# A change to a kernel

A Trainium2 kernel in raw Bass. Each change is traced through the code before it is run; then its result is given, and at the end why.

## The inputs

From the reference program:

~~~python
D_MODEL = 1024
BATCH = 1
SEQ = 512
DEPTH = 1
GRID_W = 64
CTX_LEN = 256
RMS_EPS = 1e-6
D_MIX = 2 * D_MODEL
HEAD_DIM = 64
SSD_WIDTH = D_MIX // 2
SSD_HEADS = SSD_WIDTH // HEAD_DIM
SSD_GROUPS = 4
SSD_HPG = SSD_HEADS // SSD_GROUPS
SSD_STATE = 128
SSD_CONV = 5
SSD_CHUNK = 128
SSD_CONV_DIM = SSD_WIDTH + 2 * SSD_GROUPS * SSD_STATE
HY_WIDTH = D_MIX - SSD_WIDTH
HY_HEADS = HY_WIDTH // HEAD_DIM
HY_ORDER = 2
HY_SHORT = 3
HY_EMB = 33
HY_BANDS = (HY_EMB - 1) // 2
HY_HIDDEN = 64
HY_TARGET = 1e-2
HY_FAST_DECAY = 0.3
HY_SLOW_DECAY = 1.5
HY_MAX_DECAY = math.log(HY_TARGET) / HY_FAST_DECAY
HY_MIN_DECAY = math.log(HY_TARGET) / HY_SLOW_DECAY
PEER_HEADS = 8
PEER_KEYS = 128
PEER_EXPERTS = PEER_KEYS * PEER_KEYS
PEER_TOPK = 16
PEER_DKEY = 256
PEER_BLOCK = 128
OFF_XBC = SSD_WIDTH
OFF_DT = OFF_XBC + SSD_CONV_DIM
OFF_HY = OFF_DT + 2 * SSD_HEADS
D_IN_PROJ = OFF_HY + (HY_ORDER + 1) * HY_WIDTH
DEPTH_2 = 2
ROPE_THETA = 10000.0
Q_BLOCK = 128
MLA_HEADS = 8
def setup_inputs(seed=0):
    out = dict(first_inputs(seed))
    for name, value in second_inputs(seed + 1).items():
        if name != "x":
            out[name + "_2"] = value
    return out
def setup_inputs(seed=0):
    import zlib
    import numpy as np
    out = dict(_drawn_inputs(seed))
    spreads = {}
    factors = {'ctx': 3.095,
     'norm1': 2.821,
     'ssd_conv_b': 3.69,
     'ssd_d': 8.0,
     'ssd_norm': 4.584,
     'hy_b1': 3.011,
     'hy_norm': 4.807,
     'final_norm': 2.749,
     'ctx_2': 3.59,
     'b_mod_2': 8.0,
     'ln1_g_2': 11.782,
     'ln1_b_2': 12.63,
     'ln2_g_2': 11.363,
     'ln2_b_2': 13.233,
     'ffn_conv_b_2': 38.386,
     'mla_q_norm_2': 8.0,
     'mla_w_qb_2': 7.876,
     'mla_kv_norm_2': 8.0,
     'mla_w_kvb_2': 2.805,
     'swa_sink_2': 64.0,
     'diff_lam_q1_2': 2.905,
     'diff_lam_k1_2': 5.572,
     'diff_lam_q2_2': 8.0,
     'diff_lam_k2_2': 8.0,
     'diff_subln_g_2': 64.0}
    for name, (base, spread) in spreads.items():
        noise = np.random.default_rng([zlib.crc32(name.encode()), seed]).standard_normal(out[name].shape)
        drawn = base * np.exp(spread * noise) if base else spread * noise
        out[name] = jnp.asarray(drawn.astype(out[name].dtype))
    for name, factor in factors.items():
        out[name] = (out[name] * factor).astype(out[name].dtype)
    return out
~~~

## The kernel

This version passes the check below. Parts that the changes do not touch are left out, as marked.

~~~python
import math
from contextlib import ExitStack
import numpy as np
import concourse.bass as bass
from concourse import mybir
F = mybir.dt.float32
FR = mybir.dt.float32r
U32 = mybir.dt.uint32
ALU = mybir.AluOpType
AF = mybir.ActivationFunctionType
AX = mybir.AxisListType.X
EPS = 1e-6
# ... lines 13 to 25 left out
SEG2, SEG1 = [(0, 512), (512, 768)], [(0, 512)]
def v3(ap, b):
    return ap.rearrange("p (a b) -> p a b", b=b)
def v4(ap, b, c):
    return ap.rearrange("p (a b c) -> p a b c", b=b, c=c)
def bc(ap, axis, shape):
    return ap.unsqueeze(axis).to_broadcast(shape)
# ... lines 33 to 35 left out
    def up(self, *name):
        self.n += 1
        if name:
            self.name(*name)
        return self.sem, 1
# ... lines 41 to 43 left out
    def at(self, *name):
        return self.sem, 1 if self.table is None else self.table[name]
    def now(self):
        return self.sem, self.n
# ... lines 48 to 50 left out
    def up(self):
        self.n += 16
        return self.sem, 16
    def at(self, nth=1):
        return self.sem, 16 * nth
# ... lines 56 to 58 left out
    def wait_ge(self, *counts):
        for c in counts:
            if c is None:
                continue
            if isinstance(c, list):
                self.wait_ge(*c)
                continue
            sem, n = c
            if n > self.had.get(id(sem), 0):
                self.had[id(sem)] = n
                self.e.wait_ge(sem, n)
class Blank:
    def then_inc(self, sem, n):
        return self
# ... lines 73 to 79 left out
        self.nc, self.size, self.offset, self.at, self.names = nc, size, offset, 0, {}
    def take(self, name, n, dtype=F):
        self.at += -self.at % 8
        a, self.at = self.at, self.at + n
        assert self.at <= self.size, (name, self.at, self.size)
        key = f"{name}_{a}_{n}"
        if key not in self.names:
# ... lines 87 to 92 left out
        self.ap, self.table, self.use, self.user, self.prev, self.ends, self.at = ap, table, {}, [None] * 8, {}, {}, {}
# ... lines 94 to 98 left out
        self.at[among] = (i + n) % len(among)
        ids = among[i:i + n]
        assert ids[-1] - ids[0] == n - 1 and name not in self.use, name
        self.use[name] = ids
# ... lines 103 to 106 left out
    def of(self, name):
        ids = self.use[name]
        return self.ap[:, 512 * ids[0]:512 * (ids[-1] + 1)]
# ... lines 110 to 113 left out
    def over(self, name, *counts):
        self.ends.setdefault(name, []).extend(counts)
class Ring:
# ... lines 117 to 120 left out
    def of(self, name, cols=None):
        i = self.place[name]
        s, w, parts = i % self.n, self.order[i][2], self.order[i][3]
        return self.ap[0:parts, 1024 * s:1024 * s + w]
    def at(self, name):
        i = self.place[name]
        return self.sems[i % self.n], 16 * (i // self.n + 1)
    def over(self, name, *counts):
        assert name not in self.ends
        self.ends[name] = counts
    def load(self, sp, last=None):
        while self.next < len(self.order) and (last is None or self.next <= self.place[last]):
            name, src, w, parts = self.order[self.next]
# ... lines 134 to 179 left out
def project(k, pe, name, x, segs, M=128, each=None):
# ... lines 181 to 183 left out
        bank = k.B.take((name, s))
# ... lines 185 to 191 left out
def project_abreast(k, pe, names, x, segs, each, among=(0, 1, 2, 3, 4, 5, 6, 7)):
    for n in names:
        pe.wait_ge(k.W.split(n))
        for s in range(len(segs)):
            k.B.take((n, s), 1, among)
            pe.wait_ge(k.B.free((n, s)))
    for q in range(8):
        qs = slice(128 * q, 128 * q + 128)
        pe.wait_ge(each(q))
        for n in names:
            hi, lo = k.W.pair(n)
            for s, (a, b) in enumerate(segs):
                i = trio(pe.e, k.B.of((n, s))[:, 0:b - a], (hi[:, qs], lo[:, qs]), x(q, s), q == 0, q == 7)
                if q == 7:
                    i.then_inc(*k.P.up(n, s))
    for n in names:
        k.P.name("used", n)
SECONDS = (1, 3, 5, 7)
def second_made(k, key, q):
    return k.G.at(key, "f", q) if q in SECONDS else k.V.at(key, "f", q)
# ... lines 212 to 215 left out
def tensor_columns(k, pe, key, sources, n, w, among=(0, 1, 2, 3, 4, 5, 6, 7)):
    bank = k.B.take((key, "col"), 1, among)
    pe.wait_ge(k.B.free((key, "col")))
    for i2, (x, ready) in enumerate(sources):
# ... lines 220 to 223 left out
def tensor_along(k, pe, key, segs, among=(0, 1, 2, 3, 4, 5, 6, 7)):
    for s in range(len(segs)):
        k.B.take((key, "rb", s), 1, among)
        pe.wait_ge(k.B.free((key, "rb", s)))
    for s, (a, b) in enumerate(segs):
        bank = k.B.of((key, "rb", s))
        pe.wait_ge(k.V.at(key, "r"))
        for c in range(a // 128, b // 128):
            i = mm(pe.e, bank[:, 128 * c - a:128 * c - a + 128], k.r8[:, c:c + 1].to_broadcast([128, 128]), k.sq["ident"])
        i.then_inc(*k.P.up(key, "rb", s))
# ... lines 234 to 251 left out
    m.at = k.base
# ... lines 253 to 265 left out
    m.at = sprev
    k.ch, k.cl = [m.rounded("ch", 256) for _ in range(8)], [m.rounded("cl", 256) for _ in range(8)]
    k.raws, k.accs = [m.take("raw", 776) for _ in range(2)], [m.take("acc", 768) for _ in range(2)]
    m.at = k.rest
    k.f3 = v3(m.take("xin", 4096), 512)
    m.at = k.base
    k.c3 = v3(m.take("cin", 2048), 256)
    m.at = at_xl
    k.sqt, k.rstd1 = [m.take("sq1", 768) for _ in range(2)], m.take("rstd1", 768)
    m.at = at_BT
    k.mrow = m.take("mrow", 2048)
    k.wdt = [m.rounded("wdt", 256) for _ in range(2)]
    m.at = at_small
# ... lines 279 to 288 left out
def tensor_inproj(k, pe):
    e, P, V, A, B, R = pe.e, k.P, k.V, k.A, k.B, k.R
    pe.wait_ge(k.consts)
    for s, n in enumerate((512, 256)):
        bank = B.take(("ms1", s))
# ... lines 294 to 307 left out
    bank = B.take("modT")
# ... lines 309 to 315 left out
    def turned(j):
        lat = k.sil[j % 2] if j < 8 else k.B3[:, j - 8, :]
        bank = B.take(("xT", j), 2)
        pe.wait_ge(A.at("silu1", j), B.free(("xT", j)))
        for q in range(6):
            src = lat[:, 128 * q:128 * q + 128] if q < 4 else k.sil[j % 2][:, 128 * q:128 * q + 128]
# ... lines 322 to 325 left out
        bank = B.take(("wdt", s))
# ... lines 327 to 349 left out
    e, P, V, A, B, R = dv.e, k.P, k.V, k.A, k.B, k.R
    dv.wait_ge(k.consts)
    for s, (lo, hi, src, g, xh, xo) in enumerate(k.inputs1):
# ... lines 353 to 369 left out
    for s, (lo, hi, src, g, xh, xo) in enumerate(k.inputs1):
# ... lines 371 to 382 left out
        bank = B.of(("xT", j))
# ... lines 384 to 457 left out
def scalar_inproj(k, ac):
    e, P, V, A, B, R, W = ac.e, k.P, k.V, k.A, k.B, k.R, k.W
    ac.wait_ge(k.consts)
    W.hi(ac, ("win", 0))
    for s, (lo, hi, src, g, xh, xo) in enumerate(k.inputs1):
# ... lines 463 to 474 left out
    for q in range(4):
        ac.wait_ge(P.at("mod0", 7, 1))
        e.copy(k.mrow[0:2, 512 * q:512 * q + 512], B.of(("mod0", q))[0:2, :]).then_inc(*A.up("mrow", q))
        B.over(("mod0", q), A.now())
    for s, (lo, hi, src, g, xh, xo) in enumerate(k.inputs1):
        for j in range(8):
            ac.wait_ge(V.at("norm1", s, j), V.at("gain1"))
            x = src[:, j, :]
            e.activation(x, x, AF.Identity, scale=g[:, j:j + 1], bias=k.mod1[:, j, s:s + 1]).then_inc(*A.up())
            ac.wait_ge(A.now())
            e.copy(xh[j], x).then_inc(*A.up("f1", s, j))
# ... lines 486 to 491 left out
    for j in range(16):
        raw, acc, si = k.raws[j % 2], k.accs[j % 2], k.sil[j % 2]
        if j == 0:
            ac.wait_ge(k.R.at("wdt"))
            e.copy(k.wdt[0], k.R.of("wdt")).then_inc(*A.up("hi", "wdt"))
        W.hi(ac, ("win", 8 + j))
        if j == 3:
            x, ex, s, q, p, dt, a, AA = k.dtp
            ac.wait_ge(V.at("dtabs"))
            e.activation(ex, ex, AF.Exp, scale=-1.0).then_inc(*A.up("dtexp"))
            e.activation(AA[:, 0:32], k.row["alog"], AF.Exp).then_inc(*A.up("alog"))
        for s, (off, n) in enumerate(((2, 512), (518, 256))[:2 if j < 12 else 1]):
            ac.wait_ge(P.at(("win", 8 + j), s), V.at("conv1", j - 2) if j > 1 else k.G.at("raw1", j))
            e.copy(raw[:, off:off + n], B.of((("win", 8 + j), s))[:, 0:n]).then_inc(*A.up())
# ... lines 506 to 525 left out
    e, W, G = po.e, k.W, k.G
# ... lines 527 to 541 left out
    m.at = k.rest
# ... lines 543 to 546 left out
    m.at = k.rest + 6656
# ... lines 548 to 550 left out
    m.at = k.rest + 7424
# ... lines 552 to 554 left out
    for at in (5120, 7424):
        m.at = k.rest + at
        k.xws.append(m.take("xw", 1024))
SIX = (0, 1, 2, 3, 4, 5)
ORDERS = ((0, (4, 5, 0, 1, 2)), (1, (5, 4, 3, 2, 1)))
MASKS = [("le", "gt", "le"), ("ge", "lt", "ge")]
def tensor_ssd(k, pe):
    e, P, V, A, G, B, S = pe.e, k.P, k.V, k.A, k.G, k.B, k.sq
# ... lines 563 to 572 left out
    for c in range(4):
        cs = slice(128 * c, 128 * c + 128)
        bank = B.take(("CB", c), 1, SIX)
# ... lines 576 to 604 left out
        for i2 in range(2):
            bank = B.take(("yT", c, i2), 1, SIX)
            pe.wait_ge(B.free(("yT", c, i2)))
# ... lines 608 to 610 left out
            i.then_inc(*P.up("yT", c, i2))
    P.name("end", "ssd2")
def vector_ssd(k, dv):
    e, P, V, A, G, B, S = dv.e, k.P, k.V, k.A, k.G, k.B, k.sq
    E5, Sp = k.E5, k.Sp
    everyone(k, dv, "inproj")
    for d, order in ORDERS:
        prev, cur = None, (0 if d == 0 else 3)
        for st, c in enumerate(order):
# ... lines 620 to 628 left out
            else:
                dv.wait_ge(V.now())
                e.tensor_tensor(v3(dst, 64), v3(Sp[:, d, prev, :], 64), bc(E5[:, 2, d, c], 2, [128, 16, 64]), ALU.mult).then_inc(*V.up())
# ... lines 632 to 637 left out
    for c in range(4):
        cs, y = slice(128 * c, 128 * c + 128), k.ys[c % 2]
        bank = B.of(("CB", c))
        dv.wait_ge(P.at("CB", c))
        for d in range(2):
            e.tensor_tensor(v3(k.CB[d], 128), v3(bank, 128), bc(S[MASKS[d][0]], 1, [128, 4, 128]), ALU.mult).then_inc(*V.up())
        B.over(("CB", c), V.now())
        dv.wait_ge(P.at("off", c, 0), c > 1 and P.at("yT", c - 2, 1) or None)
        e.tensor_tensor(v3(y, 64), v3(B.of(("off", c, 0)), 64), bc(E5[:, 0, 0, c], 2, [128, 16, 64]), ALU.mult).then_inc(*V.up())
        B.over(("off", c, 0), V.now())
        dv.wait_ge(P.at("off", c, 1))
        e.tensor_tensor(v3(tmp, 64), v3(B.of(("off", c, 1)), 64), bc(E5[:, 0, 1, c], 2, [128, 16, 64]), ALU.mult).then_inc(*V.up())
# ... lines 650 to 653 left out
        e.tensor_tensor(v3(tmp, 64), v3(k.xl3[:, c, :], 64), bc(k.row["dskip"], 2, [128, 16, 64]), ALU.mult).then_inc(*V.up())
        dv.wait_ge(V.now())
        e.tensor_tensor(y, y, tmp, ALU.add).then_inc(*V.up())
        for g in range(4):
            for d in range(2):
                M = k.M[2 * (g % 2) + d]
                dv.wait_ge(A.at("M", c, g, d))
                e.tensor_tensor(v3(M, 128), v3(M, 128), bc(k.CB[d][:, 128 * g:128 * g + 128], 1, [128, 4, 128]), ALU.mult).then_inc(*V.up("M", c, g, d))
# ... lines 662 to 664 left out
        for i2 in range(2):
            z = k.z3[:, 4 * i2:4 * i2 + 4, cs]
            dv.wait_ge(P.at("yT", c, i2))
            e.tensor_tensor(z, z, v3(B.of(("yT", c, i2)), 128), ALU.mult).then_inc(*V.up())
# ... lines 669 to 671 left out
    e, P, V, A, B = ac.e, k.P, k.V, k.A, k.B
# ... lines 673 to 682 left out
def pool_ssd(k, po):
    e, P, V, A, G, S = po.e, k.P, k.V, k.A, k.G, k.sq
    n = 0
    for d, order in ORDERS:
        po.wait_ge(V.at("wd", d), V.at("xT", 7))
        for st, c in enumerate(order):
# ... lines 689 to 691 left out
            e.tensor_tensor(v3(xw, 64), v3(xs, 64), bc(k.wd4[:, d, c], 2, [128, 16, 64]), ALU.mult).then_inc(*G.up("xw", d, st))
# ... lines 693 to 695 left out
    for c in range(4):
        po.wait_ge(P.at("yb", c - 1, 3) if c else None)
        for d in range(2):
            e.tensor_tensor(v3(k.xd[d], 64), v3(k.xl3[:, c, :], 64), bc(k.dt[:, c, 16 * d:16 * d + 16], 2, [128, 16, 64]), ALU.mult).then_inc(*G.up("xd", c, d))
# ... lines 700 to 706 left out
def tensor_means(k, pe, key, n, sq, place, rows, among=(0, 1, 2, 3, 4, 5, 6, 7)):
    bank = k.B.take((key, "ms"), 1, among)
# ... lines 709 to 722 left out
def tensor_back(k, pe, key, g, w, out, among=(0, 1, 2, 3, 4, 5, 6, 7)):
    bank = k.B.take((key, "back", g), 1, among)
# ... lines 725 to 728 left out
    m.at = k.base + 12288
    k.v, k.x1, k.x2 = (v3(m.take(n, 4096), 512) for n in ("hv", "hx1", "hx2"))
    k.dft1, k.dft2, k.dft3 = m.take("dft1", 2304), m.take("dft2", 2048), m.take("dft3", 2048)
    at = m.at
    m.at = k.base + 24576
    k.zsq, k.zr = [m.take("zsq", 512) for _ in range(8)], m.take("zr", 512)
    m.at = at
# ... lines 736 to 742 left out
    m.at = top
# ... lines 744 to 748 left out
    m.at = k.base + 4096
    k.ut, k.fE, k.fO = (v3(m.take(n, 2048), 512) for n in ("ut", "fE", "fO"))
    k.Wk = [m.take("Wk", 512) for _ in range(4)]
ORDER_HY = [(hf, od) for hf in range(2) for od in range(2)]
# ... lines 753 to 756 left out
def tensor_hyena(k, pe):
    e, P, V, A, G, B, R = pe.e, k.P, k.V, k.A, k.G, k.B, k.R
# ... lines 759 to 778 left out
    def filters(n):
        hf, od = ORDER_HY[n]
        w3 = R.of(("hyw3", n))
        bank = B.take(("dir", n))
# ... lines 783 to 795 left out
    for n, (hf, od) in enumerate(ORDER_HY):
# ... lines 797 to 839 left out
def vector_hyena(k, dv):
    e, P, V, A, G, B, R = dv.e, k.P, k.V, k.A, k.G, k.B, k.R
# ... lines 842 to 885 left out
    def filters(n):
        hf, od = ORDER_HY[n]
# ... lines 888 to 905 left out
    def fold(n):
        hf, od = ORDER_HY[n]
# ... lines 908 to 914 left out
    for n, (hf, od) in enumerate(ORDER_HY):
# ... lines 916 to 960 left out
def scalar_hyena(k, ac):
    e, P, V, A, G, B, W = ac.e, k.P, k.V, k.A, k.G, k.B, k.W
    everyone(k, ac, "ssd2")
    for j in range(24):
        W.hi(ac, ("win", 24 + j))
        ac.wait_ge(P.at(("win", 24 + j), 0), V.at("hconv", j - 2) if j > 1 else G.at("hraw"))
        e.copy(k.hraw[j % 2][:, 2:514], B.of((("win", 24 + j), 0))).then_inc(*A.up("hraw", j))
# ... lines 968 to 976 left out
        if j == 18:
# ... lines 978 to 980 left out
            e.copy(k.h2n[0:64, :], k.h2[0:64, :]).then_inc(*A.up())
# ... lines 982 to 984 left out
    for n, (hf, od) in enumerate(ORDER_HY):
# ... lines 986 to 991 left out
        for q in range(4):
            ac.wait_ge(P.at("uT", n, q), P.at("U", n - 1, 3, 1) if n else None)
            e.copy(k.ut[:, q, :], B.of(("uT", n, q))).then_inc(*A.up("ut", n, q))
# ... lines 995 to 999 left out
def pool_hyena(k, po):
    e, P, V, A, G, B, W = po.e, k.P, k.V, k.A, k.G, k.B, k.W
# ... lines 1002 to 1005 left out
    for j in range(24):
        W.lo(po, ("win", 24 + j))
        if j == 10:
            po.wait_ge(P.at("ssdn", "back", 3))
            for dst, src, t in zip((k.dft1, k.dft2, k.dft3), ("dft1", "dft2", "dft3"), k.dft):
                e.dma_start(dst, k.d[src]).then_inc(*t.up())
# ... lines 1012 to 1034 left out
    k.mem.at = k.base + 8192
    k.h = v3(k.mem.take("h", 4096), 512)
    k.crow0b = k.dft1[:, 0:1024]
def out_half(k, pe, j, i2):
    e, P, V, B, R = pe.e, k.P, k.V, k.B, k.R
# ... lines 1040 to 1043 left out
    pe.wait_ge(R.at(("wout", j, i2)))
# ... lines 1045 to 1048 left out
    i.then_inc(*P.up("out", j, i2))
# ... lines 1050 to 1068 left out
def vector_out(k, dv):
    e, P, V, A, B, R = dv.e, k.P, k.V, k.A, k.B, k.R
# ... lines 1071 to 1077 left out
    e.tensor_copy(v3(k.KK[0:16, 512:1536], 64), bc(k.sq["ident"][0:16, 0:16], 2, [16, 16, 64])).then_inc(*V.up())
# ... lines 1079 to 1103 left out
    A, V, x2 = k.A, k.V, k.x2
# ... lines 1105 to 1131 left out
    m.at = k.base
    k.pfh, k.pfl = [m.rounded("pfh", 512) for _ in range(8)], [m.rounded("pfl", 512) for _ in range(8)]
    m.at = low = k.base + 12288
    k.psq, k.psum = [m.take("psq", 512) for _ in range(4)], m.take("psum2", 512)
    k.pg2 = m.take("pg2", 8)
    k.pft = [m.take("pft", 512) for _ in range(8)]
    m.at = low
    k.EG = [m.take("EG", 512) for _ in range(3)]
# ... lines 1140 to 1149 left out
    k.mx, k.esel, k.gate = m.take("mx", 8), m.take("esel", 256), m.take("gate", 128)
    at2 = m.at
    m.at = at1 + 5120
    k.EG.append(m.take("EG", 512))
    m.at = at1
    k.o1 = [m.take("o1", 512) for _ in range(NO)]
    k.o2 = [m.take("o2", 512) for _ in range(NO)]
    m.at = at2
    k.gl0 = [m.take("gl0", 512) for _ in range(EARLY)]
    k.stage = [m.take("stage", 4096) for _ in range(2)]
    m.at = low
# ... lines 1161 to 1165 left out
    m.at = low
    m.at = low + 4096
    k.fsq, k.fsum = [m.take("fsq", 512) for _ in range(4)], m.take("fsum", 512)
def tensor_route(k, pe):
    e, P, V, A, G, B = pe.e, k.P, k.V, k.A, k.G, k.B
    tensor_columns(k, pe, "n2", squares(k, "sq2", k.psum, k.psq), 4, k.sq["m1024"][:, 0:1])
    tensor_along(k, pe, "n2", SEG1)
    P.name("end", "norm2")
    def scores(n):
        bank = B.take(("sc", n))
# ... lines 1176 to 1179 left out
    project_abreast(k, pe, [("wq", n) for n in range(2)], k.px, SEG1, lambda q: second_made(k, "n2", q))
    for n in range(2, 16):
        project(k, pe, ("wq", n), k.px, SEG1)
# ... lines 1183 to 1187 left out
    for n in range(EARLY):
        project(k, pe, ("U", n), k.px, SEG1)
    everyone(k, pe, "top")
    def choose(tt):
        bank = B.take(("eg", tt), 1, (6, 7))
        pe.wait_ge(V.at("esel", tt), V.at("gate", tt), B.free(("eg", tt)))
        for i2, src in enumerate((k.esel[:, 0:128], k.esel[:, 128:256], k.gate)):
            i = turn_in(k, e, bank[:, 128 * i2:128 * i2 + 128], src)
        i.then_inc(*P.up("eg", tt))
    choose(0)
    for u in range(128):
        tt, n = u // 32, u % NO
        bank = B.take(("sp", u), 1, SIX)
# ... lines 1201 to 1207 stand in the diff
            choose(tt + 1)
# ... lines 1209 to 1219 stand in the diff
    for a, v, x, tmp in groups:
        e.max(v[:, 0:8], a).then_inc(*V.up())
    dv.wait_ge(V.now())
    for a, v, x, tmp in groups:
# ... lines 1224 to 1232 left out
def vector_route(k, dv):
    e, P, V, A, G, B, S = dv.e, k.P, k.V, k.A, k.G, k.B, k.sq
# ... lines 1235 to 1237 left out
    dv.wait_ge(P.at("n2", "rb", 0))
    for j in range(10):
        if j < 8:
            e.scalar_tensor_tensor(out=k.pft[j], in0=h[:, j, :], scalar=k.pg2[:, j:j + 1], in1=B.of(("n2", "rb", 0)), op0=ALU.mult,
                                   op1=ALU.mult).then_inc(*V.up("n2", "x", j))
            if j == 7:
                B.over(("n2", "rb", 0), V.now())
# ... lines 1245 to 1258 left out
    def choose(tt):
        v4_ = k.val[:, tt, :].rearrange("p (h s k) -> p h s k", h=8, s=2)
        f4 = k.fidx[:, tt, :].rearrange("p (h s k) -> p h s k", h=8, s=2)
        for hd in range(8):
            c = k.cand[:, 256 * hd:256 * hd + 256]
            e.tensor_tensor(v3(c, 16), bc(v4_[:, hd, 0, :], 2, [128, 16, 16]), bc(v4_[:, hd, 1, :], 1, [128, 16, 16]), ALU.add).then_inc(*V.up())
# ... lines 1265 to 1291 left out
        for s in range(2):
# ... lines 1293 to 1299 left out
            e.tensor_tensor(o4, bc(v3(k.hiF, 16), 3, [128, 8, 16, 16]),
                            k.row["i16"].unsqueeze(1).unsqueeze(1).to_broadcast([128, 8, 16, 16]), ALU.is_equal).then_inc(*V.up())
            yield
            dv.wait_ge(V.now())
            e.tensor_tensor(o4, o4, bc(f4[:, :, s, :], 2, [128, 8, 16, 16]), ALU.mult).then_inc(*V.up())
# ... lines 1305 to 1314 left out
        e.tensor_tensor(g3, g3, bc(k.mx, 2, [128, 8, 16]), ALU.mult).then_inc(*V.up("gate", tt))
    def chosen(tt):
        dv.wait_ge(P.at("eg", tt))
        bank = B.of(("eg", tt))
        for i in range(3):
            e.tensor_copy(k.EG[i][:, 128 * tt:128 * tt + 128], bank[:, 128 * i:128 * i + 128]).then_inc(*V.up())
        e.tensor_scalar(k.EG[3][:, 128 * tt:128 * tt + 128], bank[:, 256:384], -1.0, None, ALU.mult).then_inc(*V.up())
        V.name("EG", tt)
    for _ in choose(0):
        pass
    chosen(0)
    dv.wait_ge(V.now())
    for u in range(128):
        tt, n = u // 32, u % NO
        if u % 32 == 0:
# ... lines 1330 to 1338 stand in the diff
        if u % 32 == 28 and tt < 3:
            chosen(tt + 1)
    V.name("end", "route")
def scalar_route(k, ac):
    e, P, V, A, B, W = ac.e, k.P, k.V, k.A, k.B, k.W
# ... lines 1344 to 1346 left out
    for j in range(8):
        x = k.pft[j]
        ac.wait_ge(V.at("n2", "x", j))
        e.activation(k.pfh[j], x, AF.Identity, bias=k.mod1[:, 24 + j, 0:1]).then_inc(*A.up("n2", "hi", j))
        if j in SECONDS:
            ac.wait_ge(A.now())
            e.activation(x, x, AF.Identity, bias=k.mod1[:, 24 + j, 0:1]).then_inc(*A.up("n2", "g", j))
    A.name("end", "norm2")
    def scores(n):
        ac.wait_ge(P.at("sc", n), V.at("top", n - 3) if n > 2 else None)
        e.copy(k.sc[n % 3], B.of(("sc", n))).then_inc(*A.up("sc", n))
        B.over(("sc", n), A.now())
    for n in range(16):
# ... lines 1360 to 1362 left out
        e.copy(k.qs[n % 2], B.of((("wq", n), 0))).then_inc(*A.up("qs", n))
# ... lines 1364 to 1374 left out
    def choose(tt):
        ac.wait_ge(V.at("best", tt))
        e.activation(k.gate, k.gate, AF.Exp).then_inc(*A.up("gexp", tt))
    def gates(u):
        n = u % NO
        o = [k.o1[n][:, 128 * i:128 * i + 128] for i in range(4)]
        q = 4 * u
        if own_o1(u) == "scalar":
            ac.wait_ge(V.at("EG", u // 32), P.at("sp", u - NO) if u >= NO else None)
            for i in range(4):
                e.activation(o[i], k.sq["iota"], AF.Abs, scale=-1.0, bias=k.EG[0][:, q + i:q + i + 1]).then_inc(*A.up())
# ... lines 1386 to 1395 stand in the diff
        ac.wait_ge(P.at("sp", u), k.stl[ch % 2].at(ch // 2) if ch > 1 else None)
        e.copy(sg[:, :, 4 * q:4 * q + 4], B.of(("sp", u)).rearrange("p (t e) -> p e t", e=128)).then_inc(*A.up("sp", u))
        B.over(("sp", u), A.now())
    choose(0)
    for u in range(128):
        gates(u)
# ... lines 1402 to 1408 left out
def pool_route(k, po):
    e, P, V, G, W, S = po.e, k.P, k.V, k.G, k.W, k.sq
# ... lines 1411 to 1422 left out
    for u in range(128):
        n = u % NO
        if own_o1(u) == "fused":
            po.wait_ge(V.at("EG", u // 32), P.at("sp", u - NO) if u >= NO else None)
            for i in range(4):
# ... lines 1428 to 1437 stand in the diff
    return [n for n in (2 * gi + 2, 2 * gi + 3) if AHEAD <= n < 128]
def gelus(k, n):
    return k.gl0[n] if n < EARLY else k.gl[(n - EARLY) % 3]
def tensor_experts(k, pe):
    e, P, V, A, G, B, W = pe.e, k.P, k.V, k.A, k.G, k.B, k.W
    everyone(k, pe, "route")
    def down(gi):
# ... lines 1445 to 1447 left out
        for j in range(8):
# ... lines 1449 to 1451 left out
            for i2, n in enumerate(ns):
                i = trio(e, bank, (ws[i2][0][:, js], ws[i2][1][:, js]), (k.Ah[n % 4], k.Al[n % 4]), i2 == 0, i2 == 1)
# ... lines 1454 to 1456 left out
    for n in range(EARLY, AHEAD):
        project(k, pe, ("U", n), k.px, SEG1)
    for gi in range(NG):
        for n in ups(gi):
            project(k, pe, ("U", n), k.px, SEG1)
# ... lines 1462 to 1464 left out
    tensor_along(k, pe, "n3", SEG1)
    P.name("end", "first")
def vector_experts(k, dv):
    e, P, V, A, B, R = dv.e, k.P, k.V, k.A, k.B, k.R
# ... lines 1469 to 1471 left out
    def up(n):
        b = n // 4
        G4 = k.Gb[b % 2].rearrange("p (c e t) -> p c e t", c=16, e=4)
        x, y = gelus(k, n), k.pr[n % 3]
        dv.wait_ge(A.at("gelu", n), k.Gl[b % 2].at(b // 2 + 1))
        e.tensor_tensor(v3(y, 32), v3(x, 32), G4[:, :, n % 4, :], ALU.mult).then_inc(*V.up("act", n))
        dv.wait_ge(A.at("Ah", n), P.at("used", ("V", n - 4)) if n > 3 else None)
        e.tensor_tensor(k.Al[n % 4], y, k.Ah[n % 4].bitcast(F), ALU.subtract).then_inc(*V.up("A", n))
# ... lines 1480 to 1489 left out
        both = 48 if i == 0 else 16
# ... lines 1491 to 1517 left out
def scalar_experts(k, ac):
    e, P, V, A, B, W = ac.e, k.P, k.V, k.A, k.B, k.W
# ... lines 1520 to 1523 left out
    def up(n):
        W.hi(ac, ("U", n))
        ac.wait_ge(P.at(("U", n), 0), V.at("A", n - 3) if n - 3 >= EARLY else None)
        e.activation(gelus(k, n), B.of((("U", n), 0)), AF.Gelu).then_inc(*A.up("gelu", n))
        B.over((("U", n), 0), A.now())
    def rounded(n):
        ac.wait_ge(V.at("act", n), P.at("used", ("V", n - 4)) if n > 3 else None)
        e.copy(k.Ah[n % 4], k.pr[n % 3]).then_inc(*A.up("Ah", n))
# ... lines 1532 to 1553 left out
    e, G, W = po.e, k.G, k.W
# ... lines 1555 to 1571 left out
    m.at = k.base
# ... lines 1573 to 1575 left out
    k.rstd = m.take("rstd", 768)
    k.lnv = {}
    for key in ("ff0", "od", "ff1"):
# ... lines 1579 to 1591 left out
    e, V, c = dv.e, k.V, k.lnv[key]
# ... lines 1593 to 1602 left out
def vector_apply(k, dv, key, src, segs, tmp, fh, fl):
    e, V, c = dv.e, k.V, k.lnv[key]
    dv.wait_ge(V.at(key, "gains"))
    for j in range(10):
        if j < 8:
            x = tmp[j % 4]
            dv.wait_ge(second_made(k, key, j - 4) if j > 3 else None)
            for s, (a, b) in enumerate(segs):
                dv.wait_ge(k.P.at(src, "rb", s))
                e.scalar_tensor_tensor(out=x[:, a:b], in0=k.X[:, j, a:b], scalar=c.gain[s][:, j:j + 1], in1=k.B.of((src, "rb", s))[:, 0:b - a],
                                       op0=ALU.mult, op1=ALU.mult).then_inc(*V.up())
                if j == 7:
                    k.B.over((src, "rb", s), V.now())
# ... lines 1616 to 1624 left out
def scalar_apply(k, ac, key, src, segs, tmp, fh):
    e, A, c = ac.e, k.A, k.lnv[key]
    for j in range(8):
        x = tmp[j % 4]
        ac.wait_ge(k.V.at(key, "x", j))
        for s, (a, b) in enumerate(segs):
            e.activation(fh[j][:, a:b], x[:, a:b], AF.Identity, bias=c.bias[s][:, j:j + 1]).then_inc(*A.up())
        A.name(key, "hi", j)
        if j in SECONDS:
            ac.wait_ge(A.now())
# ... lines 1635 to 1643 stand in the diff
    for j in range(8):
        x = k.X[:, j, 0:n]
        e.scalar_tensor_tensor(out=x, in0=x, scalar=c.ga[:, j:j + 1], in1=k.rstd[:, 0:n], op0=ALU.mult, op1=ALU.mult).then_inc(*V.up())
    dv.wait_ge(V.now())
    for j in range(8):
# ... lines 1649 to 1652 left out
def vector_last(k, dv):
    e, V = dv.e, k.V
    dv.wait_ge(k.P.at("ff1", "rb", 0))
    for j in range(8):
        x = k.X[:, j, 0:512]
        e.scalar_tensor_tensor(out=x, in0=x, scalar=k.vec["ln2g"][:, 8 + j:9 + j], in1=k.B.of(("ff1", "rb", 0)), op0=ALU.mult,
                               op1=ALU.mult).then_inc(*V.up("last", j))
def scalar_last(k, ac):
    for j in range(8):
        x = k.X[:, j, 0:512]
        ac.wait_ge(k.V.at("last", j))
        ac.e.activation(x, x, AF.Identity, bias=k.vec["ln2b"][:, 8 + j:9 + j]).then_inc(*k.A.up("out", j, "last"))
# ... lines 1665 to 1671 left out
        bank = k.B.of((key, "mean", s))
# ... lines 1673 to 1677 left out
def tensor_norm(k, pe, key, segs, sqt, total):
    for s in range(len(segs)):
        k.B.take((key, "var", s), 1, SIX)
        pe.wait_ge(k.B.free((key, "var", s)))
    for j in range(8):
        pe.wait_ge(k.A.at(key, "sq", j))
        for s, (a, b) in enumerate(segs):
            h = slice(64 * ((j + s) % 2), 64 * ((j + s) % 2) + 64)
            i = mm(pe.e, k.B.of((key, "var", s))[h, 0:b - a], k.sq["m1024"][:, 0:64], sqt[j % 4][:, a:b], j < 2, j > 5)
# ... lines 1687 to 1693 stand in the diff
    for j in range(8):
        for s, (a, b) in enumerate(segs):
            e.tensor_tensor(k.X[:, j, a:b], k.X[:, j, a:b], B.of((key, "mean", s))[:, 0:b - a], ALU.subtract).then_inc(*V.up())
        V.name(key, "sub", j)
# ... lines 1698 to 1700 left out
def scalar_norm(k, ac, key, segs, sqt, total):
    e, A, n = ac.e, k.A, segs[-1][1]
# ... lines 1703 to 1705 left out
    for s, (a, b) in enumerate(segs):
        ac.wait_ge(k.P.at(key, "var", 7))
        e.copy(total[:, a:b], k.B.of((key, "var", s))[:, 0:b - a]).then_inc(*A.up(key, "sums", s))
        k.B.over((key, "var", s), A.now())
    scalar_column(k, ac, key, n // 128)
def tensor_residual(k, pe, key, wname, x3, segs, sqt, total, each=None):
# ... lines 1712 to 1723 left out
def project_in(k, pe, name, x, segs, each=None, among=(0, 1, 2, 3, 4, 5)):
# ... lines 1725 to 1727 left out
        bank = k.B.take((name, s), 1, among)
# ... lines 1729 to 1736 left out
    e, V, B = dv.e, k.V, k.B
# ... lines 1738 to 1758 left out
        m.at = k.top
# ... lines 1760 to 1765 left out
def tensor_feed(k, pe, i, segs, before, after):
    e, P, V, A, G, B, W, f = pe.e, k.P, k.V, k.A, k.G, k.B, k.W, k.ff[i]
    key = "ff%d" % i
    everyone(k, pe, before)
    fx = lambda q, s: (f.fh[q][:, segs[s][0]:segs[s][1]], f.fl[q][:, segs[s][0]:segs[s][1]])
# ... lines 1771 to 1777 stand in the diff
    def down(gi):
        js = (2 * gi, 2 * gi + 1)
        among = EIGHT if gi < 10 else SIX
        if gi == 10:
# ... lines 1782 to 1785 left out
        for q in range(8):
            qs = slice(128 * q, 128 * q + 128)
            for s, (a, b) in enumerate(segs):
                bank = B.take((key, "down", gi, q, s), 1, among)
                pe.wait_ge(B.free((key, "down", gi, q, s)))
                for i2, j in enumerate(js):
                    ins = trio(e, bank[:, 0:b - a], (ws[i2][0][:, qs], ws[i2][1][:, qs]), (f.hh[j % 4][:, a:b], f.hl[j % 4][:, a:b]), i2 == 0, i2 == 1)
# ... lines 1793 to 1808 left out
    e, P, V, A, G, B, f = dv.e, k.P, k.V, k.A, k.G, k.B, k.ff[i]
    key, n = "ff%d" % i, segs[-1][1]
# ... lines 1811 to 1814 left out
    def up(gi):
        for j in (2 * gi, 2 * gi + 1):
            raw, acc, x = f.raws[j % 2], f.accs[j % 2], f.hid[j % 2]
            w = k.vec["fcw"][:, 66 * i + 3 * j:66 * i + 3 * j + 3]
            dv.wait_ge(A.at(key, "raw", j))
            for base, (a, b) in zip((1, 517), segs):
                o, w0 = acc[:, a:b], b - a
                e.tensor_scalar(o, raw[:, base:base + w0], w[:, 0:1], k.vec["fcb"][:, 22 * i + j:22 * i + j + 1], ALU.mult, ALU.add).then_inc(*V.up())
                for q in (1, 2):
                    dv.wait_ge(V.now())
                    e.scalar_tensor_tensor(out=o, in0=raw[:, base + q:base + q + w0], scalar=w[:, q:q + 1], in1=o, op0=ALU.mult, op1=ALU.add).then_inc(*V.up())
            V.name(key, "conv", j)
            dv.wait_ge(A.at(key, "silu", j))
            for s, (a, b) in enumerate(segs):
                dv.wait_ge(P.at(("up", i, j), s))
                e.tensor_tensor(x[:, a:b], acc[:, a:b], B.of((("up", i, j), s))[:, 0:b - a], ALU.mult).then_inc(*V.up())
                B.over((("up", i, j), s), V.now())
            V.name(key, "hid", j)
            dv.wait_ge(A.at(key, "hh", j), P.at("used", ("down", i, j - 4)) if j > 3 else None)
            e.tensor_tensor(f.hl[j % 4], x, f.hh[j % 4].bitcast(F), ALU.subtract).then_inc(*V.up(key, "hl", j))
# ... lines 1835 to 1851 left out
def scalar_feed(k, ac, i, segs, m, before, after):
    e, P, V, A, G, B, W, f = ac.e, k.P, k.V, k.A, k.G, k.B, k.W, k.ff[i]
    key = "ff%d" % i
# ... lines 1855 to 1857 left out
    def up(gi):
        for j in (2 * gi, 2 * gi + 1):
            raw, acc, x = f.raws[j % 2], f.accs[j % 2], f.hid[j % 2]
            if j:
                W.hi(ac, ("gate", i, j))
            for s, (off, (a, b)) in enumerate(zip((2, 518), segs)):
                ac.wait_ge(P.at(("gate", i, j), s), V.at(key, "conv", j - 2) if j > 1 else G.at(key, "raw"))
                e.copy(raw[:, off:off + b - a], B.of((("gate", i, j), s))[:, 0:b - a]).then_inc(*A.up())
                B.over((("gate", i, j), s), A.now())
            A.name(key, "raw", j)
            ac.wait_ge(V.at(key, "conv", j))
            e.activation(acc, acc, AF.Silu).then_inc(*A.up(key, "silu", j))
            W.hi(ac, ("up", i, j))
            ac.wait_ge(V.at(key, "hid", j), P.at("used", ("down", i, j - 4)) if j > 3 else None)
            e.copy(f.hh[j % 4], x).then_inc(*A.up(key, "hh", j))
# ... lines 1873 to 1883 left out
    e, G, W, f = po.e, k.G, k.W, k.ff[i]
    key, n = "ff%d" % i, segs[-1][1]
# ... lines 1886 to 1891 left out
    def up(gi):
        for j in (2 * gi, 2 * gi + 1):
            if j:
                W.lo(po, ("gate", i, j))
            W.lo(po, ("up", i, j))
# ... lines 1897 to 1911 left out
        self.keys = sum(p[3] for p in pieces[0])
# ... lines 1913 to 1915 left out
        self.key, self.units, self.p, self.PT, self.st = key, units, P, PT, st
# ... lines 1917 to 1924 left out
    e, P, B, u, key = pe.e, k.P, k.B, at.units[i], at.key
# ... lines 1926 to 1952 left out
    s, before = at.s(i, w), 2 * i + w - len(at.st)
# ... lines 1954 to 1961 left out
    e, P, V, A, B, key = pe.e, k.P, k.V, k.A, k.B, at.key
# ... lines 1963 to 1965 left out
        bank = B.take((key, "pt", i, w), 1 if u.keys <= 512 else 2, SIX)
# ... lines 1967 to 1990 left out
    e, P, V, A, B, key = dv.e, k.P, k.V, k.A, k.B, at.key
# ... lines 1992 to 2013 left out
def scalar_attend(k, ac, at, prepare):
    e, P, V, A, B, key = ac.e, k.P, k.V, k.A, k.B, at.key
# ... lines 2016 to 2018 left out
    def turned(i, w):
        n, before = at.units[i].keys, at.last_values(i, w)
        ac.wait_ge(P.at(key, "pt", i, w), P.at(key, "o", before) if before is not None else None)
        e.copy(at.pt(i, w)[:, 0:n], B.of((key, "pt", i, w))[:, 0:n]).then_inc(*A.up(key, "pt", i, w))
        B.over((key, "pt", i, w), A.now())
    def values(i):
        ac.wait_ge(P.at(key, "o", i))
        e.copy(at.units[i].out[0], B.of((key, "o", i))[:, 0:128]).then_inc(*A.up(key, "o", i))
# ... lines 2027 to 2046 left out
    e, P, V, A, G, B, key = pe.e, k.P, k.V, k.A, k.G, k.B, at.key
# ... lines 2048 to 2075 left out
    e, P, V, A, B, key = dv.e, k.P, k.V, k.A, k.B, at.key
# ... lines 2077 to 2101 left out
def scalar_differ(k, ac, at):
    e, P, V, A, G, B, key = ac.e, k.P, k.V, k.A, k.G, k.B, at.key
# ... lines 2104 to 2109 left out
    def turned(i):
        ac.wait_ge(P.at(key, "pt", i, 0), P.at(key, "o", i - 2) if i > 1 else None)
        e.copy(at.PT[i % 2][:, 0:512], B.of((key, "tail"))[:, 0:512]).then_inc(*A.up(key, "pt", i))
    def values(i):
        ac.wait_ge(P.at(key, "o", i))
        e.copy(at.units[i].out, B.of((key, "tail"))[:, 512:640]).then_inc(*A.up(key, "o", i))
# ... lines 2116 to 2128 left out
    e, G = po.e, k.G
# ... lines 2130 to 2136 left out
    bank = k.B.take(("rot", name), 1, among)
# ... lines 2138 to 2228 left out
def evacuate(k, ac, name, out, p=128, segs=SEG2, split=True, times=None):
    if split:
        k.W.hi(ac, name)
    for s, (a, b) in enumerate(segs):
# ... lines 2233 to 2235 left out
        else:
            ac.e.copy(out[0:p, a:b], k.B.of((name, s))[0:p, 0:b - a]).then_inc(*k.A.up("ev", name, s))
# ... lines 2238 to 2242 left out
def tensor_even(k, pe):
    e, P, V, A, G, B, W, f = pe.e, k.P, k.V, k.A, k.G, k.B, k.W, k.ev
    everyone(k, pe, "first")
    fx = lambda q, s: (f.fh[q][:, SEG2[s][0]:SEG2[s][1]], f.fl[q][:, SEG2[s][0]:SEG2[s][1]])
# ... lines 2247 to 2297 left out
def vector_even(k, dv):
# ... lines 2299 to 2306 left out
    for j in range(10):
        if j < 8:
            x = f.aff[j % 4]
            dv.wait_ge(V.at("X0", j), second_made(k, "ev", j - 4) if j > 3 else None)
# ... lines 2311 to 2319 left out
    rstd = f.P[0]
    vector_rms(k, dv, "qan", 2, rstd)
    for j in range(2):
        e.scalar_tensor_tensor(out=f.qa[:, j, :], in0=f.qa[:, j, :], scalar=k.vec["qn"][:, j:j + 1], in1=rstd, op0=ALU.mult, op1=ALU.mult).then_inc(*V.up())
    V.name("qa")
    vector_rms(k, dv, "kvn", 1, rstd)
    e.scalar_tensor_tensor(out=f.kva, in0=f.kva, scalar=k.vec["kvn"], in1=rstd, op0=ALU.mult, op1=ALU.mult).then_inc(*V.up("kva"))
# ... lines 2327 to 2347 left out
def scalar_even(k, ac):
# ... lines 2349 to 2352 left out
    for j in range(8):
        ac.wait_ge(V.at("X0", f.behind[j]))
        for s, (a, b) in enumerate(SEG2):
            e.activation(f.fh[j][:, a:b], k.X[:, j, a:b], AF.Identity, scale=k.ones16[:, 8 * s + j:8 * s + j + 1], bias=m[:, j, s:s + 1]).then_inc(*A.up())
        A.name("ev", "hi", j)
    rstd = f.P[0]
# ... lines 2359 to 2364 left out
    for c in range(6):
        ac.wait_ge(P.at("Vm", c), second_made(k, "ev", 7), second_made(k, "ev", 6), [G.at("ev", "f", j) for j in SECONDS])
        e.copy(f.Vm[:, c, :], B.of(("Vm", c))).then_inc(*A.up("Vm", c))
# ... lines 2368 to 2372 left out
    for c in range(6):
        ac.wait_ge(P.at("Vs", c))
        e.copy(f.Vs[:, c, :], B.of(("Vs", c))[:, 0:128]).then_inc(*A.up("Vs", c))
# ... lines 2376 to 2378 left out
    def prepare(h):
# ... lines 2380 to 2385 left out
        for s, (a, b) in enumerate(SEG2):
            ac.wait_ge(P.at("kb", h, s))
            e.copy(kk[0:64, a:b], B.of(("kb", h, s))[0:64, 0:b - a]).then_inc(*A.up("kb", h, s))
# ... lines 2389 to 2458 left out
            units.append(Unit(pieces, [[f.Vd[:, c, 128 * h:128 * h + 128] for c in range(6)]], f.O[:, h, qs], done=square(h) if qt == 3 else None))
    f.at = Attention("oda", units, lambda i, w: f.P2[i % 2] if w else f.P[i % 3], f.PT, k.st)
    f.at.sum = lambda i: f.sums[:, 8 * (i % 4) + i // 4:8 * (i % 4) + i // 4 + 1]
def tensor_odd(k, pe):
# ... lines 2463 to 2469 stand in the diff
        dst = f.q[:, j, :] if j < 8 else f.k[:, j - 8, :]
        tensor_rotate(k, pe, ("d", j), dst[:, 0:512], "r128", A.at("ev", ("dqk", j), 0))
    for hf in range(2):
        for c in range(6):
            B.take(("Vd", hf, c))
            pe.wait_ge(B.free(("Vd", hf, c)))
        for kq in range(4):
# ... lines 2477 to 2479 left out
            for c in range(6):
                cs = slice(128 * c, 128 * c + 128)
                for i2 in range(2):
                    q = 2 * kq + i2
                    i = trio(e, B.of(("Vd", hf, c)), (f.fh[q][:, cs], f.fl[q][:, cs]), tuple(w[:, 512 * i2:512 * i2 + 512] for w in (hi, lo)), q == 0, q == 7)
# ... lines 2485 to 2490 left out
    bank = B.take("sums", 1, SIX)
# ... lines 2492 to 2495 left out
    tensor_means(k, pe, "odn", 8, lambda h: f.q1[:, 512 * h:512 * h + 512], lambda h: k.vec["z128"][:, 7 - h:15 - h], 8, SIX)
    for h in range(8):
        tensor_back(k, pe, "odn", h, k.sq["ident"][0:8, h:h + 1].to_broadcast([8, 128]), f.k1[0:8, 0:512], SIX)
    tensor_residual(k, pe, "res1", "dout", lambda q, s: (f.oh[q], f.ol[q]), SEG1, f.four, f.P[0],
                    lambda q: (G if q % 2 else V).at("odn", "f", q))
    P.name("end", "res1")
def vector_odd(k, dv):
    e, P, V, A, G, B, f, m = dv.e, k.P, k.V, k.A, k.G, k.B, k.od, k.mods2[1]
# ... lines 2504 to 2542 left out
def scalar_odd(k, ac):
# ... lines 2544 to 2552 left out
    for hf in range(2):
        for kq in range(4):
            W.hi(ac, ("dv", 4 * hf + kq))
        for c in range(6):
            ac.wait_ge(P.at(("dv", 4 * hf + 3), c), second_made(k, "od", 7), second_made(k, "od", 6), [G.at("od", "f", j) for j in SECONDS])
            e.copy(f.Vd[:, c, 512 * hf:512 * hf + 512], B.of(("Vd", hf, c))).then_inc(*A.up("Vd", hf, c))
# ... lines 2559 to 2564 left out
    e.activation(f.k1[0:8, 512:1024], B.of("sums")[0:8, :], AF.Square, scale=EPS ** 0.5).then_inc(*A.up("sums"))
    B.over("sums", A.now())
    scalar_means(k, ac, "odn", 8, f.k1[:, 0:512])
    for h in range(8):
        ac.wait_ge(V.at("odn", "o", h))
        e.copy(f.oh[h], f.O[:, h, :]).then_inc(*A.up("odn", "oh", h))
# ... lines 2571 to 2758 left out
    def up(gi):
        t = []
        for j in (2 * gi, 2 * gi + 1):
            t += [(("gate", i, j), d["wgate"][22 * i + j], 1024, 4, 6, 0), (("up", i, j), d["wup"][22 * i + j], 1024, 4, 6, 0)]
        return t
# ... lines 2764 to 2768 left out
def load_order(d, W, tiles):
    src = {t[0]: (t[0], t[1], t[2], 128) for t in tiles}
# ... lines 2771 to 2861 left out
def pool_program(k, po):
    for t, (dst, src) in zip(k.cl3, zip(k.consts3, ("squares", "vecs", "rows"))):
        po.e.dma_start(dst, k.d[src]).then_inc(*t.up())
# ... lines 2865 to 2971 left out
def kernel(**inputs):
# ... lines 2973 to 2977 left out
    d["gates"] = nc.dram_tensor("gates", (16, 128, 4096), F, kind="Internal").ap()
# ... lines 2979 to 2982 left out
~~~

## The check

Each version is built for the chip and then run in the instruction-level simulator with its race detector on. The run must end, and the outputs must be finite and agree with the reference within bounds. A version can fail by a data race, a semaphore race, a deadlock, NaN or inf, wrong values, a read of memory that it has not written, or a refusal by the build. The simulator fills memory that was never written with NaN and refuses most reads of bytes that still belong to an earlier tile. The race detector takes semaphore waits and drains, with what follows from them, as order. Queue order serves between TensorE's matmuls and transposes, except in the row-tile case below; on another engine it does not order a compute instruction's write after an earlier compute instruction's read, whatever the distance. It also counts as data races, when nothing orders them, two engines on one PSUM bank and 32-partition quadrant, reads included; two matmuls from different row tiles of one tiling mode into one bank and quadrant; and two Pool instructions in which different Q7 cores both read or both write the same 16 partitions, the cores being counted from each operand's start partition. A wait on an engine's compute instruction covers its earlier compute instructions. Most reads of SBUF or PSUM bytes last written under another tensor's name are refused, padding included.

## Change 1, to the kernel above

~~~diff
--- before.py
+++ after.py
@@ -1201,7 +1201,7 @@
         pe.wait_ge(B.free(("sp", u)), V.at("o2", u))
         for i2 in range(4):
             o = slice(128 * i2, 128 * i2 + 128)
-            pe.wait_ge(G.at("o1", u) if own_o1(u) == "pool" else (G if own_o1(u) == "fused" else A).at("o1", u, i2))
+            pe.wait_ge({"fused": G, "vector": V, "scalar": A}[own_o1(u)].at("o1", u, i2))
             i = mm(e, bank[:, o], k.o2[n][:, o], k.o1[n][:, o])
         i.then_inc(*P.up("sp", u))
         if u % 32 == 24 and tt < 3:
@@ -1209,11 +1209,11 @@
     P.name("end", "route")
 def own_o1(u):
     if u >= 96:
-        return "gates" if u % 3 == 2 else "pool"
+        return ("fused", "vector", "vector", "scalar", "fused", "vector", "vector")[u % 7]
     i = u % 32 - u % 32 // 16
-    return "pool" if u % 16 == 15 else "scalar" if 13 * i % 30 < 13 else "fused"
-def marks(k, u, which):
-    at = 128 * which + 4 * u % 128
+    return "vector" if u % 16 == 15 else "scalar" if 13 * i % 30 < 13 else "fused"
+def marks(k, u):
+    at = 128 + 4 * u % 128
     return k.sq["iota"].unsqueeze(1).to_broadcast([128, 4, 128]), bc(k.B.of(("eg", u // 32))[:, at:at + 4], 2, [128, 4, 128])
 def top16(k, dv, groups):
     e, V = dv.e, k.V
@@ -1330,9 +1330,12 @@
             nxt = choose(tt + 1) if tt < 3 else iter(())
             dv.wait_ge(V.at("EG", tt))
         dv.wait_ge(P.at("sp", u - NO) if u >= NO else None)
-        e.tensor_tensor(v3(k.o2[n], 128), *marks(k, u, 1), ALU.is_equal).then_inc(*V.up("o2", u))
-        if own_o1(u) in ("pool", "gates"):
-            e.tensor_tensor(v3(k.o1[n], 128), *marks(k, u, 0), ALU.is_equal).then_inc(*V.up("keys", u))
+        e.tensor_tensor(v3(k.o2[n], 128), *marks(k, u), ALU.is_equal).then_inc(*V.up("o2", u))
+        if own_o1(u) == "vector":
+            for i in range(4):
+                q = 4 * u + i
+                e.tensor_scalar(k.o1[n][:, 128 * i:128 * i + 128], S["iota"], k.EG[0][:, q:q + 1], k.EG[2][:, q:q + 1], ALU.is_equal,
+                                ALU.mult).then_inc(*V.up("o1", u, i))
         if u % 32 == 31:
             B.over(("eg", tt), V.now())
         next(nxt, None)
@@ -1386,10 +1389,6 @@
             ac.wait_ge(A.now())
             for i in range(4):
                 e.activation(o[i], o[i], AF.Relu, scale=k.EG[3][:, q + i:q + i + 1], bias=k.EG[2][:, q + i:q + i + 1]).then_inc(*A.up("o1", u, i))
-        if own_o1(u) == "gates":
-            ac.wait_ge(V.at("keys", u))
-            for i in range(4):
-                e.activation(o[i], o[i], AF.Identity, scale=k.EG[2][:, q + i:q + i + 1]).then_inc(*A.up("o1", u, i))
     def spread(u):
         ch, q = u // 8, u % 8
         sg = v3(k.stage[ch % 2], 32)
@@ -1428,10 +1427,6 @@
                 q = 4 * u + i
                 e.tensor_scalar(k.o1[n][:, 128 * i:128 * i + 128], S["iota"], k.EG[0][:, q:q + 1], k.EG[2][:, q:q + 1], ALU.is_equal,
                                 ALU.mult).then_inc(*G.up("o1", u, i))
-        if own_o1(u) == "pool":
-            po.wait_ge(V.at("keys", u))
-            x = v3(k.o1[n], 128)
-            e.tensor_tensor(x, x, bc(k.EG[2][:, 4 * u:4 * u + 4], 2, [128, 4, 128]), ALU.mult).then_inc(*G.up("o1", u))
     G.name("end", "route")
 NG, AHEAD = 64, 9
 def ups(gi):
@@ -1635,9 +1630,10 @@
             for s, (a, b) in enumerate(segs):
                 e.activation(x[:, a:b], x[:, a:b], AF.Identity, bias=c.bias[s][:, j:j + 1]).then_inc(*A.up())
             A.name(key, "g", j)
-    for s, (a, b) in enumerate(segs):
-        e.copy(k.rstd[:, a:b], k.B.of((src, "rb", s))[:, 0:b - a]).then_inc(*A.up(key, "rstd", s))
-        k.B.over((src, "rb", s), A.now())
+        if j == 4:
+            for s, (a, b) in enumerate(segs):
+                e.copy(k.rstd[:, a:b], k.B.of((src, "rb", s))[:, 0:b - a]).then_inc(*A.up(key, "rstd", s))
+                k.B.over((src, "rb", s), A.now())
 def vector_keep(k, dv, key, n):
     e, V, c = dv.e, k.V, k.lnv[key]
     dv.wait_ge(k.A.at(key, "rstd", (n - 1) // 512), V.now())
@@ -1687,7 +1683,7 @@
         i.then_inc(*k.P.up(key, "var", j))
     n = segs[-1][1] // 128
     tensor_columns(k, pe, key, [(total, lambda c: k.A.at(key, "sums", c // 4))], n, k.sel, SIX)
-    tensor_along(k, pe, key, segs, SIX)
+    tensor_along(k, pe, key, segs, (6, 7))
 def vector_norm(k, dv, key, segs):
     e, V, B = dv.e, k.V, k.B
     dv.wait_ge(k.P.at(key, "mean"))
@@ -1771,7 +1767,7 @@
     def up(gi):
         for j in (2 * gi, 2 * gi + 1):
             if j == 0:
-                project_abreast(k, pe, [("gate", i, j), ("up", i, j)], fx, segs, lambda q: second_made(k, key, q))
+                project_abreast(k, pe, [("gate", i, j), ("up", i, j)], fx, segs, lambda q: second_made(k, key, q), SIX)
                 continue
             project_in(k, pe, ("gate", i, j), fx, segs, None, EIGHT)
             project_in(k, pe, ("up", i, j), fx, segs, None, EIGHT)
@@ -2463,7 +2459,7 @@
     e, P, V, A, G, B, W, f = pe.e, k.P, k.V, k.A, k.G, k.B, k.W, k.od
     everyone(k, pe, "ff0")
     fx = lambda q, s: (f.fh[q][:, SEG2[s][0]:SEG2[s][1]], f.fl[q][:, SEG2[s][0]:SEG2[s][1]])
-    project_abreast(k, pe, [("dqk", j) for j in range(2)], fx, SEG1, lambda q: second_made(k, "od", q))
+    project_abreast(k, pe, [("dqk", j) for j in range(2)], fx, SEG1, lambda q: second_made(k, "od", q), SIX)
     for j in range(16):
         if j > 1:
             project(k, pe, ("dqk", j), fx, SEG1 if j < 8 else SEG2)
~~~

### Trace

1. The hunks, in order.
- tensor_route: the wait on `o1` is picked by owner: G, V or A `.at("o1", u, i2)`.
- `own_o1`: "pool" and "gates" go, "vector" comes; `marks` loses `which` and reads columns 128.. of bank `("eg", u // 32)`.
- vector_route: for "vector" units, four `tensor_scalar` write `k.o1[n]` from `S["iota"]`, `k.EG[0]`, `k.EG[2]`, named `V("o1", u, i)`.
- scalar_route: the "gates" block goes, with its wait `V.at("keys", u)`.
- pool_route: the "pool" block goes, with its wait `V.at("keys", u)`.
- scalar_apply: the copy of banks `(src, "rb", s)` into `k.rstd` moves from after the loop to the end of trip `j == 4`; `A(key, "rstd", s)` and `B.over` move with it.
- tensor_norm: the `rb` banks are taken among (6, 7) and no longer among SIX.
- tensor_feed and tensor_odd: `project_abreast` takes its banks among SIX.

2. Owners and names. For u = 0: i = 0, 0 < 13, "scalar". u = 1: i = 1, 13 % 30 = 13, "fused". u = 15: "vector". u = 96: 96 % 7 = 5, "vector". u = 98: index 0, "fused". u = 101: index 3, "scalar". u = 127: 127 % 7 = 1, "vector". Every returned value is a key of the dictionary, and each owner increments `("o1", u, i)` for i in 0..3: V in the new block, A on the Relu, G in the fused block. The name `"keys"` is incremented nowhere now, and both printed waits on it are removed. No wait is left unmet.

3. New VectorE write of `k.o1[n]`. Does it overwrite a slot that TensorE still reads? Slot n = u % NO was last read by the matmuls of unit u - NO, the last of which carries `P.up("sp", u - NO)`. The line `dv.wait_ge(P.at("sp", u - NO) if u >= NO else None)` stands before the write. An earlier writer of that slot on G or A was waited for by TensorE before those matmuls, so the same wait orders that write too. For u < NO the first "vector" unit is 15, as it was for the old `keys` write, and the bytes are under the same name. This one closes on the `sp` wait.

4. New reads of `k.EG[0]`, `k.EG[2]` on VectorE. Column q = 4u + i runs to 4·127 + 3 = 511, inside 512. Columns 128·tt.. are written by `chosen(tt)`, named `V.name("EG", tt)`, and at `u % 32 == 0` stands `dv.wait_ge(V.at("EG", tt))`. `chosen(tt + 1)` at u % 32 == 28 writes other columns. Both pointer scalars are fp32 in SBUF, the output slice is [128, 128]; the operands are legal for VectorE.

5. `marks(k, u)`: `128 + 4 * u % 128` equals the old value with `which = 1`; for u = 31, 128 + 124 = 252, four columns to 256. The bank `eg` has one reader less per unit and `B.over(("eg", tt), V.now())` at u % 32 == 31 covers all V reads. Fused units at u >= 96 on Pool wait on `V.at("EG", u // 32)` and `P.at("sp", u - NO)`, which order their reads and write. Nothing is amiss in the routing hunks.

6. The moved copy. Who touches bank `(src, "rb", s)`? TensorE writes it in `tensor_along`. In `vector_apply`, VectorE reads it on every trip j = 0..7: `in1=k.B.of((src, "rb", s))[:, 0:b - a]`, all 128 partitions, hence all four quadrants. ScalarE reads it in `e.copy(k.rstd[:, a:b], k.B.of((src, "rb", s))[:, 0:b - a])`, also on all partitions.

7. Order before the change. The copy came after trip 7 of `scalar_apply`, which holds `ac.wait_ge(k.V.at(key, "x", 7))`. That count lies at or after the trip-7 reads, since ScalarE reads `x = tmp[7 % 4]`, which those reads produce. A wait on an engine's compute instruction covers its earlier compute instructions, so all eight trips of VectorE's bank reads preceded the copy.

8. Order after the change. At j == 4 ScalarE has waited for `V.at(key, "x", 4)` at most; 4 is not in SECONDS, so no further wait comes. This covers VectorE trips 0..4 and, through them, the TensorE write. Are trips 5, 6, 7 ordered against the copy? Their printed waits:
- j = 5: `second_made(k, key, 1)` = `G.at(key, "f", 1)`.
- j = 6: `second_made(k, key, 2)` = `V.at(key, "f", 2)`.
- j = 7: `second_made(k, key, 3)` = `G.at(key, "f", 3)`.
These free `tmp[1]`, `tmp[2]`, `tmp[3]` and follow from ScalarE's counts of trips 1 to 3 at most, all issued before the copy. `P.at(src, "rb", s)` was met at trip 0.

9. Can a later ScalarE count reach VectorE before those reads? The loop runs to 10, so the second half of each trip lags by two; those lines (1616 to 1624) are left out. The copy's increment comes after `A.name(key, "hi", 4)`, so of the `hi` counts only those from `("hi", 5)` on cover it. `("hi", 5)` itself follows `V.at(key, "x", 5)`, so VectorE cannot have waited on it before its trip-5 read. The name `(key, "rstd", ...)` is awaited in `vector_keep`, which rewrites `k.X` and so follows the reads in `vector_apply`. The trip-5 read is not before the copy either, since ScalarE waits for it only at trip 5. It is unordered in both directions.

10. Finding. ScalarE's copy and VectorE's trip-5 read touch one bank and the same quadrants with nothing between them. The Trainium skill, "PSUM — Partial Sum Buffer", states that two engines on one bank and 32-partition quadrant collide, a read against a read included, and the check counts this as a data race. It holds for s = 0 at the first call of `scalar_apply`, on any schedule.

11. Bank choice. `rb` among (6, 7): two segments take two banks, one segment takes one; each is preceded by `B.free`. `project_abreast` among SIX needs 2 names × 2 segments = 4 banks in tensor_feed and 2 × 1 = 2 in tensor_odd, within six, and no longer meets the `rb` banks. The release of the `var` banks comes from `scalar_norm`'s copy, ahead of `tensor_columns`. The body of `take` and `free` is left out. `B.over` for `rb` holds both the A count and the V count at j == 7, so reuse of the bank stays ordered.

12. The write of `k.rstd` moves three trips earlier. Its earlier reader is the previous `vector_keep`, on VectorE's queue before this call's `"x"` counts, so `V.at(key, "x", 4)` covers it.

13. Weighing. The routing hunks close on the `sp` and `EG` waits, the bank hunks on their counts and `B.free`. The one fault is the read-against-read conflict of step 10, certain whatever the timing, and harmless to values in a simulator, so no other failure comes ahead of it. The forecast is a failure by a PSUM bank conflict at the moved `rstd` copy.

Verdict before the run: it fails with a data race (chance of passing: 6 in 100).

### Result

The version failed with a data race.

~~~text
PsumBankConflict: PSUM bank conflict (core 0): DVE READ(psum) and the earlier Activation READ(psum) both use PSUM bank 7, partitions 0-31, and nothing orders them: the earlier instruction is Activation instruction #1742 and engine DVE is only synchronized with Activation instructions through #1735.
Prior Instruction I-32141 : ACT TensorCopy out=[dt.float32@rstd_9504_768_280_set:[[768, 128], [1, 512]]] in=[dt.float32@psum_set+3584:[[4096, 128], [1, 512]]]  update:S[scalar_done]++1
Current Instruction I-27122 : DVE TensorScalarPtr wait:S[pool_done]>=750 out=[dt.float32@hid_32704_768_370_set:[[768, 128], [1, 512]]] in=[dt.float32@X_3280_6144_270_set+3840:[[6144, 128], [1, 512]], dt.float32@lng_10272_8_281_set+5:[[8, 128], [1, 1]], dt.float32@psum_set+3584:[[4096, 128], [1, 512]]] op0=AluOpType.mult reverse0=False op1=AluOpType.mult reverse1=False apply_transpose=False is_tensor_scalar_addr=False is_scalar_tensor_tensor=True is_tensor_tensor_scan=False negate_second_output=False  update:S[vector_done]++1
~~~

## Trying a fix

Steps 8 to 10 of the trace found this fault. Activation #1742 copies bank 7 into `rstd`; DVE reads it with `lng+5` and `X+3840`, 3840 = 5·768, hence trip 5. DVE is synchronized with Activation only through #1735. Trips 5 to 7 need the copy's count.

~~~diff
--- before.py
+++ after.py
@@ -1604,5 +1604,5 @@
             dv.wait_ge(second_made(k, key, j - 4) if j > 3 else None)
             for s, (a, b) in enumerate(segs):
-                dv.wait_ge(k.P.at(src, "rb", s))
+                dv.wait_ge(k.P.at(src, "rb", s), k.A.at(key, "rstd", s) if j > 4 else None)
                 e.scalar_tensor_tensor(out=x[:, a:b], in0=k.X[:, j, a:b], scalar=c.gain[s][:, j:j + 1], in1=k.B.of((src, "rb", s))[:, 0:b - a],
                                        op0=ALU.mult, op1=ALU.mult).then_inc(*V.up())
~~~

ScalarE waits for `x` 4 before its copies, and VectorE now waits for `rstd` before each trip-5 read, so both directions are ordered and the early copy stays. No cycle appears: the copies need nothing from trip 5 onward. The name `rstd` exists wherever `scalar_apply` runs with the same key, as likely at every call. The remaining risk is a bank fault in the (6, 7) or SIX choices that the first conflict hid. Chance of passing: 85 in 100.

The patched version passed the check.

The run confirms that the wait on `rstd` orders the pair and that no deadlock follows; the patched version was not run on a chip. It cures the fault: trips 0 to 4 read before the copy, 5 to 7 after it. It keeps the early copy and gives up the overlap of each bank's copy with VectorE's reads of that bank in trips 5 to 7. That `rstd` is named at every call was a guess at left-out callers.

## Why change 1 failed

The rule, stated by the check and by the Trainium skill, "PSUM — Partial Sum Buffer": two engines must be ordered on one bank and quadrant, reads included. Before the change, `ac.wait_ge(k.V.at(key, "x", j))` for j = 7 stood ahead of the copy and covered all eight trips of VectorE's reads. On a chip, by that page, reads that overlap in time raise `PSUM_COLLISION` and mostly return wrong data; this version on a chip is not run.

The trace in hindsight. The forecast was right. Steps 8 to 10 decided it and named the reported pair, the copy against the trip-5 read, s = 0. One side remark is false: step 5, "one reader less per unit"; only former "pool" and "gates" units had the `keys` read, 6 below u = 96 and 32 from there, 38 of 128. Steps 7 to 9 leaned on left-out lines of `vector_apply`; the message bears out 8 and 9, and the pass of the kernel before the change agrees with 7. Step 10's "first call" is likely, not named. Step 11 rested on the unseen `take` and `free`. No second fault was named; the patched version keeps the routing and bank hunks and the early write of `k.rstd`, and its pass settles them for the simulator only.

To carry over. When a PSUM read is moved earlier inside a loop, list the other engine's remaining reads of that bank and check that a wait orders each one before or after the moved read. Read against read on one bank and quadrant needs that order too.
